# A change to a kernel

A Trainium2 kernel in Tile. Each change is traced through the code before it is run; then its result is given, and at the end why.

## The inputs

From the reference program:

~~~python
D_MODEL = 1024
BATCH = 1
SEQ = 512
DEPTH = 2
F32 = jnp.float32
NEG = -1e30
LN_EPS = 1e-5
RMS_EPS = 1e-6
DN_ALPHA = (2.0 * DEPTH) ** 0.25
DN_BETA = (8.0 * DEPTH) ** -0.25
A_HEADS = 4
A_DK = 128
A_DV = 128
A_CHUNK = 64
A_KW = A_HEADS * A_DK
A_VW = A_HEADS * A_DV
B_WIDTH = 512
B_GROUP = 16
B_GROUPS = B_WIDTH // B_GROUP
B_STATE = 64
DT_MIN = 1e-3
DT_MAX = 1e-1
HEAD_DIM = 64
C_HEADS = 8
C_KV = 2
WINDOW = 128
D_HEADS = 8
D_KV = 2
MOBA_BLOCK = 256
MOBA_TOPK = 3
MOBA_QCHUNK = 64
C_QW = C_HEADS * HEAD_DIM
C_KVW = C_KV * HEAD_DIM
D_QW = D_HEADS * HEAD_DIM
D_KVW = D_KV * HEAD_DIM
EV_IN = 2 * A_KW + 2 * A_VW + B_WIDTH
EV_MIX = A_VW + B_WIDTH
OD_IN = C_QW + 2 * C_KVW + D_QW + 2 * D_KVW
OD_MIX = C_QW + D_QW
N_GROUPS = 4
EXP_PER_GROUP = 4
N_EXPERTS = N_GROUPS * EXP_PER_GROUP
EXP_HIDDEN = 256
EXP_TOPK = 2
kernel_name = 'hybrid_hgrn2_s5_swa_moba_hmoe'
~~~

The reference program's inputs, by name, type and shape:

~~~text
x: float32 [1, 512, 1024]
hgrn_lb_logits: float32 [3, 512]
ev_w_in: float32 [1, 1024, 2560]
ev_a_norm: float32 [1, 512]
ev_s5_a_re: float32 [1, 32, 64]
ev_s5_a_im: float32 [1, 32, 64]
ev_s5_log_dt: float32 [1, 32]
ev_s5_b_re: float32 [1, 32, 64, 16]
ev_s5_b_im: float32 [1, 32, 64, 16]
ev_s5_c_re: float32 [1, 32, 16, 64]
ev_s5_c_im: float32 [1, 32, 16, 64]
ev_s5_d: float32 [1, 512]
ev_s5_w_glu: float32 [1, 512, 1024]
ev_w_out: float32 [1, 1024, 1024]
od_w_in: float32 [1, 1024, 1536]
od_sinks: float32 [1, 8]
od_w_out: float32 [1, 1024, 1024]
ln1_g: float32 [2, 1024]
ln1_b: float32 [2, 1024]
moe_w_group: float32 [2, 1024, 4]
moe_b_group: float32 [2, 4]
moe_w_expert: float32 [2, 1024, 16]
moe_b_expert: float32 [2, 16]
moe_w_gate_up: float32 [2, 16, 1024, 512]
moe_w_down: float32 [2, 16, 256, 1024]
ln2_g: float32 [2, 1024]
ln2_b: float32 [2, 1024]
~~~

## The kernel

This version passes the check below. Parts that the changes do not touch are left out, as marked.

~~~python
from contextlib import ExitStack
import concourse.bass as bass
import concourse.tile as tile
from concourse import mybir
from concourse.masks import make_identity
F32 = mybir.dt.float32
F32R = mybir.dt.float32r
BF = mybir.dt.bfloat16
I32 = mybir.dt.int32
U8 = mybir.dt.uint8
AF = mybir.ActivationFunctionType
ALU = mybir.AluOpType
AX = mybir.AxisListType
PSUM = bass.MemoryType.PSUM
DRAM = bass.MemoryType.DRAM
MUL, ADD, SUB = ALU.mult, ALU.add, ALU.subtract
L = 512
D = 1024
KD = D // 128
NT = L // 128
ALPHA = 4.0 ** 0.25
NEXP = 16
NOV = 7
NTILE = NEXP + NOV
NUNIT = 13
AHEAD = 6
HGY = 7
PSP = ()
YB = 1, 2, 2, 3, 2
NTMP = 64
NPREP = 8
NFIRST = 4
SPT = 1
PRE = 3
# ... lines 35 to 40 stand in the diff
    return slice(i * n, (i + 1) * n)
def weave(main, *sides):
    wait = [0] * len(sides)
    done = [False] * len(sides)
    def poke(i):
        while wait[i] <= 0 and not done[i]:
            try:
                wait[i] = next(sides[i])
            except StopIteration:
                done[i] = True
    for _ in main:
        for i in range(len(sides)):
            wait[i] -= 1
            poke(i)
    for i in range(len(sides)):
        for _ in (sides[i] if not done[i] else ()):
            pass
def run_all(gen):
    for _ in gen:
        pass
class Ops:
    def __init__(self, alloc):
        self.alloc, self.ops = alloc, []
    def __call__(self, fn, *ins, out=None):
        self.ops.append([fn, ins, out, None])
        return len(self.ops) - 1
    def emit(self):
        ops = self.ops
        n = len(ops)
        ids = lambda o: [i for i in o[1] if isinstance(i, int)]
        height = [1] * n
        for k in reversed(range(n)):
            for i in ids(ops[k]):
                height[i] = max(height[i], height[k] + 1)
        ready, t = {}, 0.0
        left = set(range(n))
        while left:
            can = [(max([ready[i] for i in ids(ops[k])], default=0.0), k) for k in left
                   if all(i in ready for i in ids(ops[k]))]
            now = max(t, min(can)[0])
            k = max((k for a, k in can if a <= now), key=lambda k: (height[k], -k))
            fn, ins, out, _ = ops[k]
            o = ops[k][3] = self.alloc() if out is None else out
            fn(o, *[ops[i][3] if isinstance(i, int) else i for i in ins])
            left.remove(k)
            t = now + 1.0
            ready[k] = now + 2.6
            yield 1
class Stream:
    def __init__(self, T):
        self.T, self.units, self.hl = T, [], {}
        self.nl = self.ns = self.inx = 0
        self.raw = {}
        self.ahead_split, self.ahead_load, self.limit = 3, 2, None
        self.pool = lambda c: False
    def add(self, load, extra=False):
        self.units.append((load, extra))
        return 2 * (len(self.units) - 1)
    def load_upto(self, u, extra=True):
        lim = len(self.units) if self.limit is None else self.limit
        while self.nl < min(u + 1, lim):
# ... lines 102 to 104 left out
            t = T.rx.tile([128, 2048], F32, name="rx") if ex else T.unit(F32)
# ... lines 106 to 109 left out
    def split_upto(self, c):
        lim = 2 * (len(self.units) if self.limit is None else self.limit)
        while self.ns < min(c + 1, lim):
            u, h = divmod(self.ns, 2)
            self.load_upto(u + self.ahead_load)
            t = self.T.unit(F32R).rearrange("p (s f) -> p s f", s=2)
            src = self.raw[u][0][:, blk(h, 1024)]
            self.T.hilo(src, t[:, 0], t[:, 1], self.pool(self.ns))
            self.hl[self.ns] = t
            if h == 1:
                self.inx -= self.raw.pop(u)[1]
            self.ns += 1
    def get(self, c, ahead=None):
        self.split_upto(c + (self.ahead_split if ahead is None else ahead))
        t = self.hl.pop(c)
        return t[:, 0], t[:, 1]
class Trunk:
# ... lines 127 to 134 left out
        self.st = Stream(self)
# ... lines 136 to 138 left out
    def acc(self):
        return self.ps.tile([128, 512], F32, name="acc", bufs=4)
# ... lines 141 to 144 left out
    def unit(self, dt):
        return self.up.tile([128, 2048], dt, name="u")
    def unit4(self, dt=F32R):
        return self.unit(dt).rearrange("p (k t) -> p k t", k=4)
    def hilo(self, src, hi, lo, pool=False):
        self.nc.scalar.copy(hi, src)
        (self.nc.gpsimd if pool else self.nc.vector).tensor_sub(lo, src, hi)
    def mm3(self, ps, ah, al, bh, bl, start, stop):
        nc = self.nc
        nc.tensor.matmul(ps, ah, bh, start=start, stop=False)
        nc.tensor.matmul(ps, ah, bl, start=False, stop=False)
        nc.tensor.matmul(ps, al, bh, start=False, stop=stop)
# ... lines 157 to 161 left out
    def consts(self):
# ... lines 163 to 170 left out
        self.x2d = self.dr.tile([L, D], F32, name="x2d")
# ... lines 172 to 203 left out
    def lnparams(self, g, b):
        nc = self.nc
        gt = self.mo.tile([128, D], F32, name="lng", bufs=1)
        bt = self.mo.tile([128, D], F32, name="lnb", bufs=1)
# ... lines 208 to 211 left out
        V = self.nc.vector
        t = lambda nm, dt=F32: pool.tile([128, n], dt, name="rq" + nm, bufs=4)
        h, m, y = t("h"), t("m"), t("i", I32)
        V.tensor_scalar(h, var, eps, 0.5, op0=ADD, op1=MUL)
# ... lines 216 to 226 left out
    def rsqrt(self, var, n, pool, eps=1e-5):
        z = pool.tile([128, n], F32, name="rqy", bufs=4)
        run_all(self.rsqrt_steps(z, var, n, pool, eps))
        return z
    def ln_stats(self, st, r, h):
        self.nc.vector.bn_stats(st[:, h, :], r[:, blk(h, 512)])
    def ln_center(self, st, r, mv):
        nc = self.nc
        nc.vector.bn_aggr(mv, st)
        for h in range(2):
            s = blk(h, 512)
            nc.vector.scalar_tensor_tensor(r[:, s], r[:, s], mv[:, 0:1], self.lnp[0][:, s], op0=SUB, op1=MUL)
    def ln_scale(self, r, rs, how):
        nc = self.nc
        for h, e in enumerate(how):
            s = blk(h, 512)
            if e == "V":
                nc.vector.scalar_tensor_tensor(r[:, s], r[:, s], rs, self.lnp[1][:, s], op0=MUL, op1=ADD)
            else:
                nc.scalar.activation(r[:, s], r[:, s], AF.Copy, scale=rs)
                nc.gpsimd.tensor_add(r[:, s], r[:, s], self.lnp[1][:, s])
    def plan(self):
        I, st, nc = self.I, self.st, self.nc
        sp = nc.sync
        def rows4(w, r0, c0, n=4, cols=512):
            def f(t):
                sp.dma_start(t.rearrange("p (k f) -> p k f", k=n),
                             w[r0:r0 + n * 128, c0:c0 + cols].rearrange("(k p) f -> p k f", p=128))
            return f
        c = self.c = {}
        def group(name, w, c0):
            c[name] = st.add(rows4(w, 0, c0))
            st.add(rows4(w, 512, c0))
        w = I["ev_w_in"][0]
        group("v", w, 1024)
        group("u", w, 2048)
        group("q", w, 0)
        group("f", w, 512)
        group("g", w, 1536)
        w = I["ev_s5_w_glu"][0]
        c["glu"] = st.add(rows4(w, 0, 0, 2, 1024))
        st.add(rows4(w, 256, 0, 2, 1024))
        w = I["ev_w_out"][0]
        for h in range(2):
            c[f"wo0{h}"] = st.add(rows4(w, 512, h * 512))
            st.add(rows4(w, 0, h * 512))
        def experts(layer):
            gu, dn = I["moe_w_gate_up"][layer], I["moe_w_down"][layer]
            c[f"moe{layer}"] = 2 * len(st.units)
            def unit(f):
                st.add(f, extra=True)
            unit(rows4(gu[0], 0, 0))
            for e in range(NEXP):
                unit(rows4(gu[e], 512, 0))
                if e + 1 < NEXP:
                    unit(rows4(gu[e + 1], 0, 0))
                unit(rows4(dn[e], 0, 0, 2, 1024))
        experts(0)
        self.end0 = len(st.units)
        w = I["od_w_in"][0]
        def kv(u):
            def f(t):
                v = t.rearrange("p (k m f) -> p k m f", k=4, m=2)
                for m in range(2):
                    sp.dma_start(v[:, :, m, :], I["od_w_in"][0][u * 512:(u + 1) * 512, 768 * m + 512:768 * m + 768]
                                 .rearrange("(k p) f -> p k f", p=128))
            return f
        c["kv"] = st.add(kv(0))
        st.add(kv(1))
        group("qc", w, 0)
        group("qd", w, 768)
        w = I["od_w_out"][0]
        def od_rows(m, h):
            def f(t):
                v = t.rearrange("p (k f) -> p k f", k=4)
                for b in range(2):
# ... lines 303 to 311 stand in the diff
    def chunk(self, c, ahead=None):
        hi, lo = self.st.get(c, ahead)
        f = lambda t: t.rearrange("p (k f) -> p k f", k=2)
        return f(hi), f(lo)
    def tok(self, c0, evac, sel):
        ac = [self.acc() for _ in range(4)]
        for c in range(4):
            hi, lo = self.chunk(c0 + c)
            for j in range(4):
                for kk in range(2):
                    k = 2 * c + kk
                    ah, al = self.xk(k, sel(j))
                    self.mm3(ac[j], ah, al, hi[:, kk], lo[:, kk], k == 0, k == 7)
                if c == 3:
                    evac(j, ac[j])
                yield
    def feat(self, c0, evac):
        ac = [self.acc() for _ in range(4)]
        for c in range(4):
            hi, lo = self.chunk(c0 + c)
            for j in range(4):
                for kk in range(2):
                    k = 2 * c + kk
                    bh, bl = self.xk(k, ALL)
                    self.mm3(ac[j], hi[:, kk, blk(j)], lo[:, kk, blk(j)], bh, bl, k == 0, k == 7)
                if c == 3:
                    evac(j, ac[j])
                yield
    def new_xT(self):
        self.xh = [self.unit4() for _ in range(2)]
        self.xl = [self.unit4() for _ in range(2)]
    def put_xT(self, src, tt):
        for h in range(2):
            self.hilo(self.transpose4(src, h), self.xh[h][:, :, blk(tt)], self.xl[h][:, :, blk(tt)])
    def even(self, x):
        nc, tc, I = self.nc, self.tc, self.I
        with ExitStack() as es:
            pj = es.enter_context(tc.tile_pool(name="pj", bufs=1))
            e5 = es.enter_context(ExitStack())
            self.s5 = e5.enter_context(tc.tile_pool(name="s5", bufs=1))
            self.new_xT()
            xr = [self.unit(F32) for _ in range(2)]
            rows = [xr[tt // 2][:, blk(tt % 2, 1024)] for tt in range(NT)]
            self.st.pool = lambda i: i in PSP
            self.s5_first()
            for tt in range(NT):
                nc.sync.dma_start(rows[tt], x[blk(tt), :])
                if tt == 0:
                    self.st.load_upto(0)
            self.st.load_upto(1)
            self.consts2()
            self.s5_loads()
            self.s5_clear()
            V = pj.tile([128, NT, 512], F32, name="V")
            U = pj.tile([128, 16, 4, 2, 16], F32, name="U")
            F = pj.tile([128, 4, 512], F32, name="F")
            Q = pj.tile([128, 4, 512], F32, name="Q")
            G = pj.tile([128, NT, 512], F32, name="G")
            c = self.c
            def steps(gen, n):
                i = 0
                for _ in gen:
# ... lines 374 to 377 left out
            for _ in range(NFIRST):
                next(prep)
            def values():
                ac = [self.acc() for _ in range(4)]
                def mm(j, W, k):
                    ah, al = self.xk(k, blk(j))
                    self.mm3(ac[j], ah, al, W[0][:, k % 2], W[1][:, k % 2], k == 0, k == 7)
                self.put_xT(rows[0], 0)
                W = [self.chunk(c["v"] + i, 1 - i) for i in range(2)]
                for j in range(NT):
# ... lines 388 to 390 left out
                    for k in range(4):
                        mm(j, W[k // 2], k)
                    yield 1
                for i in range(2, 4):
                    W = self.chunk(c["v"] + i)
                    for j in range(NT):
                        for k in range(2 * i, 2 * i + 2):
                            mm(j, W, k)
# ... lines 399 to 401 left out
            weave(values(), prep)
# ... lines 403 to 412 left out
            weave(self.tok(c["u"], put_u, lambda j: slice(j, None, 4)), tabs)
            def main():
                yield from self.feat(c["q"], lambda j, a: nc.scalar.activation(Q[:, j, :], a, AF.Silu))
                yield from self.feat(c["f"], lambda j, a: nc.scalar.activation(F[:, j, :], a, AF.Sigmoid))
                decay = self.hgrn_f(F, Q, pj)
                for _ in self.tok(c["g"], lambda j, a: nc.scalar.activation(G[:, j, :], a, AF.Silu), lambda j: blk(j)):
                    next(decay, None)
                    yield
                run_all(decay)
# ... lines 422 to 424 left out
            weave(main(), side())
            e5.close()
            self.hg = es.enter_context(tc.tile_pool(name="hg", bufs=1))
            weave(self.glu(), self.hgrn_main(V, G))
            self.hgrn_out_prep(V)
            self.wo_start(0)
            weave(self.wo_k(0, 0, (0, 1)), self.hgrn_out(V, G))
            run_all(self.wo_k(0, 0, (2, 3)))
    def hgrn_bounds(self, pj):
        nc, s5 = self.nc, self.s5
        V, lg = nc.vector, self.lbl
# ... lines 436 to 448 left out
    def hgrn_f(self, F, Q, pj):
        nc, V = self.nc, self.nc.vector
        A, B = [self.unit(F32).rearrange("p (h t) -> p h t", h=4) for _ in range(2)]
# ... lines 452 to 472 left out
    def hgrn_main(self, V, G):
# ... lines 474 to 484 left out
        for i in range(2):
            a = hg.tile([128, 4, 128], F32, name=f"atm{i}")
            nc.gpsimd.memset(a, 0.0)
            atm.append(a)
            k = hg.tile([128, 2, 4, 128], F32, name=f"ktz{i}")
            nc.gpsimd.memset(k, 0.0)
            ktz.append(k)
# ... lines 492 to 494 left out
        for h in range(4):
            z = hg.tile([128, 128], F32, name=f"S{h}", bufs=3)
            nc.gpsimd.memset(z, 0.0)
            S.append(z)
# ... lines 499 to 514 left out
        for tt in range(NT):
            k, a = ktz[tt % 2], atm[tt % 2]
            prev = []
            for hh in range(2):
# ... lines 519 to 523 left out
                for c in range(2):
                    for h in (2 * hh, 2 * hh + 1):
                        if c == 0:
                            prev.append([S[h]])
                        else:
                            prev[h].append(S[h])
# ... lines 530 to 550 left out
    def hgrn_out_prep(self, O):
# ... lines 552 to 554 left out
        self.rsm = self.rsqrt(msf, 16, hg, 1e-6).rearrange("p (a b) -> p a b", a=NT)
        self.yh, self.yl = self.unit4(), self.unit4()
    def hgrn_out(self, O, G):
        nc = self.nc
        for tt in range(NT):
# ... lines 560 to 564 left out
        for tt in range(NT):
# ... lines 566 to 568 left out
            self.hilo(tp.rearrange("p (j t) -> p j t", j=4), self.yh[:, :, blk(tt)], self.yl[:, :, blk(tt)])
            yield 1
    def s5_first(self):
        nc, s5, I = self.nc, self.s5, self.I
        self.a16 = []
        for nm in ("re", "im"):
            t = s5.tile([16, 2, 64], F32, name="a" + nm)
            nc.sync.dma_start(t, I["ev_s5_a_" + nm][0].rearrange("(g r) p -> r g p", g=2))
            self.a16.append(t)
        self.ld = s5.tile([16, 2], F32, name="ld")
        nc.sync.dma_start(self.ld, I["ev_s5_log_dt"][0].rearrange("(g r) -> r g", g=2))
    def s5_loads(self):
# ... lines 581 to 589 left out
        for nm in ("re", "im"):
# ... lines 591 to 593 left out
            self.cn.append(cn)
# ... lines 595 to 617 left out
    def s5_transposes(self):
# ... lines 619 to 624 left out
        for i in range(2):
# ... lines 626 to 630 left out
            self.C.append(c)
    def s5_prep(self):
        nc, s5, I = self.nc, self.s5, self.I
        V = nc.vector
# ... lines 635 to 647 left out
        def tt(a, b, op, out=None):
# ... lines 649 to 703 left out
        at = lambda i: [w[:, :, i - 1] for w in self.pw]
        o = at(1)
# ... lines 706 to 711 left out
        a2 = cmul(a1, a1, at(2))
        cmul(a2, a1, at(3))
        cmul(a2, a2, at(4))
# ... lines 715 to 719 left out
        self.e = [(kept(), kept()) for _ in range(7)]
# ... lines 721 to 724 left out
    def s5_inner(self):
# ... lines 726 to 729 left out
        for nm, x, y, op in (("re", self.fr, self.fi, SUB), ("im", self.fi, self.fr, ADD)):
# ... lines 731 to 734 left out
            self.Bb.append(o)
# ... lines 736 to 738 left out
    def s5_tables(self):
        V, s5 = self.nc.vector, self.s5
        Tc, Ts = [self.unit(F32).rearrange("p (r c) -> p r c", r=16) for _ in range(2)]
# ... lines 742 to 788 left out
    def s5_batches(self, U):
# ... lines 790 to 794 left out
        for q in range(4):
# ... lines 796 to 798 left out
            for i in range(2):
# ... lines 800 to 804 left out
                Vm.append(v)
# ... lines 806 to 827 left out
            for i in range(2):
# ... lines 829 to 831 left out
                dps.append(d.rearrange("p (r c) -> p r c", r=4))
# ... lines 833 to 858 left out
            Vv.tensor_add(Y[:, ps], Y[:, ps], yp.rearrange("c (r l f) -> c r l f", r=4, l=4))
            yield YB[4]
        self.Y = Y
    def glu_prep(self, U):
        nc = self.nc
        Y = self.Y
        Yg = self.unit4(F32)
        for l in range(4):
            nc.scalar.activation(Yg[:, l].rearrange("c (g r n) -> c r g n", g=2, n=16),
                                 Y[:, :, l].rearrange("c r (g n) -> c r g n", g=2), AF.Gelu_apprx_tanh)
        yield 2
        self.gh, self.gl = self.unit4(), self.unit4()
        for fb in range(4):
            tp = self.tp()
            for l in range(4):
                nc.tensor.transpose(tp[:, blk(l)], Yg[:, l, blk(fb)], self.idf)
            v = lambda t: t[:, fb, :].rearrange("p (c l) -> p l c", l=4)
            self.hilo(tp.rearrange("p (l c) -> p l c", l=4), v(self.gh), v(self.gl))
            yield 1
    def glu(self):
        nc = self.nc
        W = [self.st.get(self.c["glu"] + k, 3 - k) for k in range(4)]
        self.zh, self.zl = self.unit4(), self.unit4()
        for fb in range(4):
            z = []
            for half in range(2):
                a = self.acc()
                s = blk(4 * half + fb)
                for k in range(4):
                    self.mm3(a, W[k][0][:, s], W[k][1][:, s], self.gh[:, k, :], self.gl[:, k, :], k == 0, k == 3)
                z.append(a)
                yield
            if fb == 1:
                self.st.split_upto(self.c["glu"] + 4)
            sg = self.hg.tile([128, 512], F32, name="sg", bufs=2)
            nc.scalar.activation(sg, z[1], AF.Sigmoid)
            zz = self.hg.tile([128, 512], F32, name="zz", bufs=2)
            nc.vector.tensor_mul(zz, z[0], sg)
            self.hilo(zz, self.zh[:, fb, :], self.zl[:, fb, :])
    def wo_start(self, layer):
        self.wacc = [self.acc() for _ in range(NT)]
    def mixk(self, layer, i):
        first = layer == 0
        h, l = (self.zh, self.zl) if (i < 4) == first else (self.yh, self.yl)
        return h[:, i % 4, :], l[:, i % 4, :]
    def wo_k(self, layer, h, chunks):
        for c in chunks:
            hi, lo = self.chunk(self.c[f"wo{layer}{h}"] + c)
            for tt in range(NT):
                for kk in range(2):
                    i = 2 * c + kk
                    mh, ml = self.mixk(layer, i)
                    self.mm3(self.wacc[tt], mh[:, blk(tt)], ml[:, blk(tt)], hi[:, kk], lo[:, kk], i == 0, i == 7)
                yield
    def wo_finish(self, layer, x):
        nc, mo, I = self.nc, self.mo, self.I
        V = nc.vector
# ... lines 916 to 922 stand in the diff
        nc.gpsimd.dma_start(wg, I["moe_w_group"][layer].rearrange("(p k) e -> p k e", p=128))
        nc.gpsimd.dma_start(we, I["moe_w_expert"][layer].rearrange("(p k) e -> p k e", p=128))
        self.lnparams(I["ln1_g"][layer], I["ln1_b"][layer])
        b8 = mo.tile([128, KD], F32, name="b8", bufs=1)
        nc.gpsimd.dma_start(b8, I["ln1_b"][layer].rearrange("(p k) -> p k", p=128))
        bb = mo.tile([128, 20], F32, name="bb", bufs=1)
        nc.gpsimd.dma_start(bb[:, 0:4], I["moe_b_group"][layer].rearrange("(o e) -> o e", o=1).to_broadcast([128, 4]))
        nc.gpsimd.dma_start(bb[:, 4:20], I["moe_b_expert"][layer].rearrange("(o e) -> o e", o=1).to_broadcast([128, 16]))
        for t in self.xg:
            nc.gpsimd.memset(t, 0.0)
        nc.gpsimd.tensor_copy(wr[:, :, 0:4], wg)
        nc.gpsimd.tensor_copy(wr[:, :, 4:20], we)
        wb = mo.tile([128, KD, 20], F32, name="wb", bufs=1)
# ... lines 936 to 948 stand in the diff
        lpv = lp[:, 0:80].rearrange("p (a e) -> p a e", e=20)
# ... lines 950 to 965 stand in the diff
                nc.tensor.transpose(tp[:, blk(j)], res[tt][:, 4 * h + j::8], self.idf)
            nc.scalar.copy(xt1[tt // 2][:, tt % 2, 4 * h:4 * h + 4], tp.rearrange("p (j t) -> p j t", j=4))
        def store(tt):
            self.ln_scale(res[tt], rs[tt], "GG")
            nc.scalar.dma_start(self.x1d[blk(tt), :], res[tt])
            self.dump(f"x1_{layer}_{tt}", res[tt])
            ax = mo.tile([128, D], F32, name="row", bufs=6)
            nc.scalar.mul(ax, res[tt], ALPHA)
            return lambda: nc.scalar.dma_start(self.yd[blk(tt), :], ax)
        def logits(tt, ks):
            for k in ks:
                nc.tensor.matmul(lpv[:, tt, :], xt1[tt // 2][:, tt % 2, k], wr[:, k, :], start=k == 0, stop=k == KD - 1)
            if ks[-1] == KD - 1:
                V.scalar_tensor_tensor(lg[:, tt, :], lpv[:, tt, :], rs[tt], bb, op0=MUL, op1=ADD)
        def side():
            yield 10
            for k in range(KD):
                nc.tensor.matmul(lp[:, 80:100], self.onesf, wb[:, k, :], start=k == 0, stop=k == KD - 1)
                if k % 2:
                    yield 1
            V.tensor_add(bb, bb, lp[:, 80:100])
            for tt in range(NT):
                trans(tt, 0)
                yield 1
                trans(tt, 1)
                yield 1
                if tt < 2:
                    store(tt)()
                if tt == SPT:
                    st.load_upto(first // 2 + PRE, False)
                    st.pool, st.ahead_load = lambda i: True, 0
                    st.split_upto(first + NSP)
                    st.pool = lambda i: (i - first) % 6 == 3
                yield 1
                for k in range(0, KD, 2):
                    logits(tt, (k, k + 1))
                    yield 1
                yield 1
        weave(main(), side())
        starts = store(2), store(3)
        st.load_upto(first // 2 + EARLY, False)
        st.ahead_load = AHEAD
        self.dump(f"lg{layer}", lg)
        return lg, lambda: [f() for f in starts]
    def odd(self):
        nc, tc, I, c = self.nc, self.tc, self.I, self.c
        with ExitStack() as es:
            at = self.at = es.enter_context(tc.tile_pool(name="at", bufs=1))
            idb = at.tile([128, 128], BF, name="idb")
            nc.vector.tensor_copy(idb, self.idf)
            mf = at.tile([128, 256], F32, name="mf")
            nc.gpsimd.memset(mf, 0.0)
            nc.gpsimd.affine_select(out=mf[:, 0:128], in_=mf[:, 0:128], compare_op=ALU.is_gt, fill=-1e31, base=0,
                                    pattern=[[1, 128]], channel_multiplier=-1)
            nc.gpsimd.affine_select(out=mf[:, 128:256], in_=mf[:, 128:256], compare_op=ALU.is_ge, fill=-1e31, base=0,
                                    pattern=[[-1, 128]], channel_multiplier=1)
            mk = at.tile([128, 256], BF, name="mk")
            nc.gpsimd.tensor_copy(mk, mf)
            sk = at.tile([128, 8], F32, name="sk")
            nc.gpsimd.dma_start(sk, I["od_sinks"].to_broadcast([128, 8]))
            self.idb, self.mk, self.sk = idb, mk, sk
            self.QS = at.tile([128, 16, 512], F32R, name="QS")
            self.KH = at.tile([128, 2, 2, 512], F32R, name="KH")
            self.KL = at.tile([128, 2, 2, 512], F32R, name="KL")
            self.VH = at.tile([128, NT, 2, 128], F32R, name="VH")
            self.VL = at.tile([128, NT, 2, 128], F32R, name="VL")
            self.keys()
            def put_q(m):
                def f(j, a):
                    for b in range(2):
                        q = self.QS[:, 8 * m + 2 * j + b, :]
                        o, p = blk(b, 64), blk(1 - b, 64)
                        nc.scalar.copy(q[o], a[o])
# ... lines 1039 to 1049 stand in the diff
        st.pool = lambda c: False
        st.load_upto(c["kv"] // 2 + 1)
    def odd_start(self):
        st, c = self.st, self.c
        self.W = [self.chunk(c["kv"] + i, 3 - i) for i in range(4)]
        st.load_upto(c["qc"] // 2 + 1)
        self.new_xT()
        self.vacc = [self.acc()[:, 0:256].rearrange("p (m f) -> p m f", m=2) for _ in range(NT)]
    def kvw(self, k, m, s):
        return [t.rearrange("p k (m f) -> p k m f", m=2)[:, k % 2, m, s] for t in self.W[k // 2]]
    def odd_token(self, tt, r):
        self.nc.sync.dma_start(self.x2d[blk(tt), :], r)
        self.put_xT(r, tt)
        for k in range(KD):
            ah, al = self.xk(k, blk(tt))
            self.mm3(self.vacc[tt], ah, al, *self.kvw(k, ALL, slice(128, 256)), k == 0, k == 7)
    def keys(self):
        nc = self.nc
        for tt in range(NT):
            self.hilo(self.vacc[tt], self.VH[:, tt], self.VL[:, tt])
        for m in range(2):
            ka = self.sd()
            for k in range(KD):
                bh, bl = self.xk(k, ALL)
                self.mm3(ka, *self.kvw(k, m, slice(0, 128)), bh, bl, k == 0, k == 7)
            for g in range(2):
                o, p = blk(g, 64), blk(1 - g, 64)
                kh, kl = self.KH[:, m, g, :], self.KL[:, m, g, :]
                nc.scalar.copy(kh[o], ka[o])
                nc.vector.tensor_sub(kl[o], ka[o], kh[o])
                nc.scalar.copy(kh[p], ka[o])
                nc.vector.tensor_sub(kl[p], ka[o], kh[o])
    def attention(self):
        jobs = [(m, tt, g, p) for m in range(2) for tt in range(NT) for g in range(2) for p in range(2)]
        n = len(jobs)
        st = {}
        for i in range(n + 5):
            if i < n:
                st[i] = {}
                self.att_scores(jobs[i], st[i])
            if 1 <= i <= n:
                self.att_sum(jobs[i - 1], st[i - 1])
            if i < n:
# ... lines 1093 to 1102 stand in the diff
                self.att_exp(jobs[i], st[i])
            yield 1
    def att_scores(self, job, d):
        nc, at = self.nc, self.at
        m, tt, g, p = job
        k0 = max(0, tt - 1) if m == 0 else 0
        W = (tt + 1 - k0) * 128
        mask = self.mk[:, 256 - W:256] if m == 0 else self.mk[:, 128:256]
        mw = mask.shape[-1]
        st = at.tile([128, 6, 2], F32, name="st", bufs=4)
        one = W <= 256
        bank = None
        S = []
        for x in range(2):
            if bank is None or not one:
                bank = self.acc()
            o = bank[:, x * W:(x + 1) * W] if one else bank[:, :W]
            q = self.QS[:, 8 * m + 4 * g + 2 * p + x, blk(tt)]
            ks = slice(k0 * 128, (tt + 1) * 128)
            nc.tensor.matmul(o, q, self.KH[:, m, g, ks], start=True, stop=False)
            nc.tensor.matmul(o, q, self.KL[:, m, g, ks], start=False, stop=False)
            nc.tensor.matmul(o[:, W - mw:W], self.idb, mask, start=False, stop=True)
            S.append(o)
        if one:
            nc.vector.reduce_max(st[:, 0, :], bank[:, :2 * W].rearrange("p (i k) -> p i k", i=2), axis=AX.X)
        else:
            for x in range(2):
                nc.vector.reduce_max(st[:, 0, x:x + 1], S[x], axis=AX.X)
        d.update(S=S, st=st, W=W, k0=k0)
    def att_shift(self, job, d):
        nc, st = self.nc, d["st"]
        m, tt, g, p = job
        if m == 0:
            s2 = self.sk[:, 4 * g + 2 * p:4 * g + 2 * p + 2]
            nc.vector.scalar_tensor_tensor(st[:, 1, :], st[:, 0, :], 0.125, s2, op0=MUL, op1=ALU.max)
            nc.vector.tensor_scalar(st[:, 3, :], st[:, 1, :], -1.0, None, op0=MUL)
            nc.vector.tensor_sub(st[:, 2, :], s2, st[:, 1, :])
        else:
            nc.vector.tensor_scalar(st[:, 3, :], st[:, 0, :], -0.125, None, op0=MUL)
    def att_exp(self, job, d):
        nc, st, W = self.nc, d["st"], d["W"]
        P = d["P"] = self.at.tile([128, 2, 512], F32, name="P", bufs=5)
        for x in range(2):
            nc.scalar.activation(P[:, x, :W], d["S"][x], AF.Exp, scale=0.125, bias=st[:, 3, x:x + 1],
                                 accum_out=st[:, 4, x:x + 1])
        if job[0] == 0:
            nc.scalar.activation(st[:, 2, :], st[:, 2, :], AF.Exp)
    def att_sum(self, job, d):
        nc, st = self.nc, d["st"]
        if job[0] == 0:
            nc.vector.tensor_add(st[:, 4, :], st[:, 4, :], st[:, 2, :])
        nc.vector.reciprocal(st[:, 5, :], st[:, 4, :])
    def att_norm(self, job, d):
        nc, st, W, P = self.nc, d["st"], d["W"], d["P"]
        nc.vector.tensor_scalar(P[:, 0, :W], P[:, 0, :W], st[:, 5, 0:1], None, op0=MUL)
        nc.gpsimd.tensor_scalar(P[:, 1, :W], P[:, 1, :W], st[:, 5, 1:2], None, op0=MUL)
    def att_transpose(self, job, d):
        nc, P, nk = self.nc, d["P"], d["W"] // 128
        d["pt"] = []
        for b0 in range(0, nk, 2):
# ... lines 1163 to 1167 left out
            pt = self.at.tile([128, 2, 512], F32R, name="pt", bufs=4)
            self.hilo(tp[:, :nb * 256], pt[:, 0, :nb * 256], pt[:, 1, :nb * 256])
            d["pt"].append(pt)
    def att_values(self, job, d):
        m, tt, g, p = job
        po = d["po"] = self.sd()[:, :256]
        nk = d["W"] // 128
        for kb in range(nk):
            pt, b = d["pt"][kb // 2], kb % 2
            self.mm3(po, self.VH[:, d["k0"] + kb, m, :], self.VL[:, d["k0"] + kb, m, :],
                     pt[:, 0, blk(b, 256)], pt[:, 1, blk(b, 256)], kb == 0, kb == nk - 1)
    def att_out(self, job, d):
        m, tt, g, p = job
        hs = blk(g, 64)
        dh, dl = (self.yh, self.yl) if m == 0 else (self.zh, self.zl)
        v = lambda t: t[hs, 2 * p:2 * p + 2, blk(tt)]
        self.hilo(d["po"][hs, :].rearrange("p (i q) -> p i q", i=2), v(dh), v(dl), OUTP)
    def router(self, layer, lg):
        nc, mo = self.nc, self.mo
        V = nc.vector
        n = [0]
        def t(shape, dt=F32):
            n[0] += 1
            return mo.tile([128] + shape, dt, name=f"r{n[0]}", bufs=1)
# ... lines 1192 to 1201 left out
        V.tensor_reduce(gm, gl, axis=AX.X, op=ALU.max)
        V.tensor_tensor(e1, el, b16(M[:, 0]), op=ALU.is_lt)
        V.tensor_tensor(eg, gl, b4(gm), op=ALU.is_lt)
        V.scalar_tensor_tensor(e1, e1, 100.0, io16, op0=MUL, op1=ADD)
        V.scalar_tensor_tensor(eg, eg, 100.0, io4, op0=MUL, op1=ADD)
        V.tensor_reduce(M[:, 2], e1, axis=AX.X, op=ALU.min)
        V.tensor_reduce(gi, eg, axis=AX.X, op=ALU.min)
        V.tensor_tensor(e1, e1, b16(M[:, 2]), op=ALU.is_equal)
        V.tensor_tensor(eg, eg, b4(gi), op=ALU.is_equal)
# ... lines 1211 to 1215 left out
        V.scalar_tensor_tensor(ex, ex, 100.0, io16, op0=MUL, op1=ADD)
        V.tensor_reduce(M[:, 3], ex, axis=AX.X, op=ALU.min)
        V.tensor_mul(M, M, eg.unsqueeze(1).to_broadcast([128, 4, NT, 4]))
        V.reduce_sum(S, M, axis=AX.X)
# ... lines 1220 to 1233 left out
        V.tensor_tensor_scan(f2(inc), f2(self.rm8), f2(E), 0.0, op0=MUL, op1=ADD)
        V.tensor_tensor(P, inc, E, op=SUB)
# ... lines 1236 to 1246 left out
        V.tensor_scalar(ov, cnt, 128.5, None, op0=ALU.is_gt)
        V.tensor_scalar(fl, x, RINT, -RINT, op0=ADD, op1=ADD)
        V.scalar_tensor_tensor(ov, cnt, 256.5, ov, op0=ALU.is_gt, op1=ADD)
        V.scalar_tensor_tensor(pm, fl, -128.0, pos, op0=MUL, op1=ADD)
        V.scalar_tensor_tensor(ov, cnt, 384.5, ov, op0=ALU.is_gt, op1=ADD)
# ... lines 1252 to 1255 left out
        V.tensor_tensor_scan(io, self.one16, ov, 0.0, op0=MUL, op1=ADD)
        gp = t([NT])
        V.reduce_sum(gp, ge, axis=AX.X)
# ... lines 1259 to 1262 left out
        V.tensor_scalar(w, d, 1.0, None, op0=ADD)
# ... lines 1264 to 1266 left out
        V.scalar_tensor_tensor(z, be, 15.0, eidq, op0=ADD, op1=SUB)
# ... lines 1268 to 1272 left out
        V.scalar_tensor_tensor(z, fl, 0.5, z, op0=ALU.is_gt, op1=MUL)
# ... lines 1274 to 1311 left out
    def xgT(self, s):
        xt = self.unit(F32R).rearrange("p (s k t) -> p s k t", s=2, k=8)
# ... lines 1314 to 1317 left out
    def gate_up(self, hp, xt, c, hi, lo):
        for kk in range(2):
            k = 2 * c + kk
            self.mm3(hp, xt[:, 0, k], xt[:, 1, k], hi[:, kk], lo[:, kk], k == 0, k == 7)
    def hidden(self, s, hp):
        nc, mo = self.nc, self.mo
        sl = mo.tile([128, 256], F32, name="sl")
        nc.scalar.activation(sl, hp[:, 0:256], AF.Silu)
        hh = mo.tile([128, 256], F32, name="hh")
        nc.vector.scalar_tensor_tensor(hh, hp[:, 256:512], self.gate[:, s:s + 1], sl, op0=MUL, op1=MUL)
        return hh
    def hiddenT(self, hh):
# ... lines 1330 to 1332 left out
        ht = self.mo.tile([128, 2, 256], F32R, name="ht")
        self.hilo(tp[:, :256], ht[:, 0], ht[:, 1])
        return ht
    def down(self, s, ht, W):
        nc, mo = self.nc, self.mo
        ys = mo.tile([128, D], F32, name="row", bufs=6)
        yp = [self.acc() for _ in range(2)]
        for k in range(2):
            hi, lo = W(k)
            for c in range(2):
                cs = blk(c, 512)
                self.mm3(yp[c], ht[:, 0, blk(k)], ht[:, 1, blk(k)], hi[:, cs], lo[:, cs], k == 0, k == 1)
# ... lines 1345 to 1348 left out
    def moe(self, layer, lg, start, before, after, finish):
        nc, tc, mo, I = self.nc, self.tc, self.mo, self.I
        st = self.st
        c = self.c[f"moe{layer}"]
        router = self.router(layer, lg)
        run_all(router)
# ... lines 1355 to 1359 left out
        st.split_upto(c + 4)
        xt = self.xgT(0)
        start()
        hp = self.acc()
        for q in range(2):
            self.gate_up(hp, xt, q, *self.chunk(c + q))
        c += 2
        for e in range(NEXP):
            for q in range(2, 4):
                self.gate_up(hp, xt, q, *self.chunk(c))
                c += 1
                if q == 2 and e == 2:
                    self.lnparams(I["ln2_g"][layer], I["ln2_b"][layer])
# ... lines 1373 to 1380 left out
            if e + 1 < NEXP:
                hp = self.acc()
                for q in range(2):
                    self.gate_up(hp, xt, q, *self.chunk(c))
# ... lines 1385 to 1388 left out
        gu, dn = I["moe_w_gate_up"][layer], I["moe_w_down"][layer]
        def load(o, u):
            r = self.rx.tile([128, 2048], F32, name="rx") if u < 2 else self.unit(F32)
# ... lines 1392 to 1398 left out
        def part(r, i, pool=False):
            t = self.unit(F32R).rearrange("p (s f) -> p s f", s=2)
# ... lines 1401 to 1403 left out
        def overflow(o, r0, W, xt):
            s = NEXP + o
            if o == 0:
                r0 = load(0, 0)
                W = [part(r0, i) for i in range(2)]
# ... lines 1409 to 1412 left out
            W += [part(r1, 2), part(r1, 3), part(r2, 4, True), part(r2, 5)]
            hp = self.acc()
            for i in range(4):
                self.gate_up(hp, xt, i, *[W[i][:, j].rearrange("p (k f) -> p k f", k=2) for j in range(2)])
# ... lines 1417 to 1422 left out
            Wd = W[4:]
            if o + 1 < NOV:
                W = [part(r0, i) for i in range(2)]
            self.down(s, ht, lambda k: (Wd[k][:, 0], Wd[k][:, 1]))()
            return r0, W, xt
# ... lines 1428 to 1432 left out
        mv = mo.tile([128, NT, 2], F32, name="bnmv4", bufs=1)
        for tt in range(NT):
            r = mo.tile([128, D], F32, name="row", bufs=6)
            nc.sync.dma_start(r, self.yd[blk(tt), :])
            rows.append(r)
        after()
        V = nc.vector
        rs = mo.tile([128, NT], F32, name="lnrs", bufs=1)
        nm = mo.tile([128, NT], F32, name="lnnm", bufs=1)
        g, b = self.lnp
        lo, hi = blk(0, 512), blk(1, 512)
        sts = [mo.tile([128, 2, 6], F32, name="bnst", bufs=4) for _ in range(NT)]
        def stats(tt):
            for h in range(2):
                self.ln_stats(sts[tt], rows[tt], h)
                yield 1
            V.bn_aggr(mv[:, tt, :], sts[tt])
            yield 1
        def scale(q):
            s = blk(q, 2)
            yield from self.rsqrt_steps(rs[:, s], mv[:, s, 1], 2, mo)
            yield 1
            V.scalar_tensor_tensor(nm[:, s], mv[:, s, 0], -1.0, rs[:, s], op0=MUL, op1=MUL)
            yield 1
        def norm(tt):
            r = rows[tt]
            nc.scalar.activation(r[:, hi], r[:, hi], AF.Identity, scale=rs[:, tt:tt + 1], bias=nm[:, tt:tt + 1])
            nc.gpsimd.tensor_mul(r[:, hi], r[:, hi], g[:, hi])
            if tt < 2:
                nc.gpsimd.tensor_add(r[:, hi], r[:, hi], b[:, hi])
            V.scalar_tensor_tensor(r[:, lo], r[:, lo], mv[:, tt, 0:1], g[:, lo], op0=SUB, op1=MUL)
            yield 1
            V.scalar_tensor_tensor(r[:, lo], r[:, lo], rs[:, tt:tt + 1], b[:, lo], op0=MUL, op1=ADD)
            yield 1
            if tt >= 2:
                V.tensor_add(r[:, hi], r[:, hi], b[:, hi])
# ... lines 1469 to 1473 left out
        run_all(each(stats, 0, 1))
        weave(each(stats, 2, 3), scale(0))
        weave(each(norm, 0, 1), scale(1))
        run_all(each(norm, 2, 3))
    def run(self):
        nc, tc, I = self.nc, self.tc, self.I
        st = self.st
# ... lines 1481 to 1483 left out
        for layer in range(2):
            if layer == 0:
                st.ahead_split, st.ahead_load, st.limit = 3, 2, self.c["moe0"] // 2
# ... lines 1487 to 1489 left out
            with ExitStack() as em:
                self.mo = em.enter_context(tc.tile_pool(name="mo", bufs=2))
                self.rx = em.enter_context(tc.tile_pool(name="rxp", bufs=4))
                self.xg = []
                for i in range(4):
                    self.xg.append(self.mo.tile([128, D], F32, name=f"xg{i}", bufs=1))
                st.ahead_load = 4
                st.limit = self.end0 if layer == 0 else None
                lg = self.wo_finish(layer, x if layer == 0 else self.x2d)
                if layer == 0:
                    self.moe(layer, *lg, self.odd_load, self.odd_start, self.odd_token)
                else:
                    self.moe(layer, *lg, lambda: None, lambda: None, lambda tt, r: nc.sync.dma_start(self.out[0, blk(tt), :], r))
# ... lines 1503 to 1530 left out
~~~

## The check

Each version is built for the chip and then run in the instruction-level simulator with its race detector on. The run must end, and the outputs must be finite and agree with the reference within bounds. A version can fail by a data race, a semaphore race, a deadlock, NaN or inf, wrong values, a read of memory that it has not written, or a refusal by the build. The simulator fills memory that was never written with NaN and refuses most reads of bytes that still belong to an earlier tile. Tile gives a tile its slot at its first write; tiles of one tag take their slots in the order in which the code first writes them, while other ready work may be reordered; a deadlock over slots is found when the kernel is built.

## Change 1, to the kernel above

~~~diff
--- before.py
+++ after.py
@@ -35,6 +35,7 @@
 NSP = 2
 EARLY = 8
 OUTP = False
+QD0, QD1, WOY = 1, 1, 1
 RINT = 12582912.0
 ALL = slice(None)
 def blk(i, n=128):
@@ -303,9 +304,9 @@
                     r0 = m * 512 + b * 256
                     sp.dma_start(v[b * 64:(b + 1) * 64], I["od_w_out"][0][r0:r0 + 256, blk(h, 512)].rearrange("(i p) f -> p i f", p=64))
             return f
-        for h in range(2):
-            c[f"wo1{h}"] = st.add(od_rows(0, h))
-            st.add(od_rows(1, h))
+        for m in range(2):
+            c[f"wo1{m}"] = st.add(od_rows(m, 0))
+            st.add(od_rows(m, 1))
         experts(1)
     def xk(self, k, s):
         return self.xh[k // 4][:, k % 4, s], self.xl[k // 4][:, k % 4, s]
@@ -916,7 +917,8 @@
         res, mv, sts, rs = [], [], [], []
         for tt in range(NT):
             r = mo.tile([128, D], F32, name="row", bufs=6)
-            nc.scalar.dma_start(r, x[blk(tt), :])
+            if layer == 0:
+                nc.scalar.dma_start(r, x[blk(tt), :])
             res.append(r)
         wr = mo.tile([128, KD, 20], F32, name="wr", bufs=1)
         wg, we = [mo.tile([128, KD, n], F32, name="wr" + str(n), bufs=1) for n in (4, 16)]
@@ -936,13 +938,17 @@
         nc.gpsimd.tensor_mul(wb, wr, b8.unsqueeze(2).to_broadcast([128, KD, 20]))
         def resid(tt, h, a):
             s = blk(h, 512)
-            V.scalar_tensor_tensor(res[tt][:, s], res[tt][:, s], ALPHA, a, op0=MUL, op1=ADD)
+            if layer == 0:
+                V.scalar_tensor_tensor(res[tt][:, s], res[tt][:, s], ALPHA, a, op0=MUL, op1=ADD)
+            else:
+                V.tensor_add(res[tt][:, s], self.res[tt][:, s], a)
             self.ln_stats(sts[tt], res[tt], h)
         W = [self.chunk(self.c[f"wo{layer}1"] + c, 3 - c) for c in range(4)]
         for tt in range(NT):
             sts.append(mo.tile([128, 2, 6], F32, name="bnst", bufs=4))
             mv.append(mo.tile([128, 2], F32, name="bnmv", bufs=4))
-            resid(tt, 0, self.wacc[tt])
+            if layer == 0:
+                resid(tt, 0, self.wacc[tt])
         lg = mo.tile([128, NT, 20], F32, name="lg", bufs=1)
         xt1 = [self.unit(F32).rearrange("p (h j t) -> p h j t", h=2, j=8) for _ in range(2)]
         lp = self.sd()
@@ -950,16 +956,19 @@
         first, st = self.c[f"moe{layer}"], self.st
         def main():
             for tt in range(NT):
-                a = self.acc()
-                for i in range(8):
-                    mh, ml = self.mixk(layer, i)
-                    hi, lo = W[i // 2]
-                    self.mm3(a, mh[:, blk(tt)], ml[:, blk(tt)], hi[:, i % 2], lo[:, i % 2], i == 0, i == 7)
-                    if i == 7:
-                        resid(tt, 1, a)
-                        self.ln_center(sts[tt], res[tt], mv[tt])
-                        rs.append(self.rsqrt(mv[tt][:, 1:2], 1, mo))
-                    yield
+                for h in range(layer ^ 1, 2):
+                    a = self.acc()
+                    n = 8 if layer == 0 else 4
+                    for i in range(n):
+                        mh, ml = self.mixk(layer, 8 - n + i)
+                        hi, lo = W[i // 2 + 2 * h * layer]
+                        self.mm3(a, mh[:, blk(tt)], ml[:, blk(tt)], hi[:, i % 2], lo[:, i % 2], i == 0, i == n - 1)
+                        if i == n - 1:
+                            resid(tt, h, a)
+                            if h:
+                                self.ln_center(sts[tt], res[tt], mv[tt])
+                                rs.append(self.rsqrt(mv[tt][:, 1:2], 1, mo))
+                        yield
         def trans(tt, h):
             tp = self.tp()
             for j in range(4):
@@ -1039,11 +1048,51 @@
                         nc.vector.tensor_sub(q[p], a[o], q[o])
                 return f
             run_all(self.feat(c["qc"], put_q(0)))
-            run_all(self.feat(c["qd"], put_q(1)))
-            self.yh, self.yl, self.zh, self.zl = [self.unit4() for _ in range(4)]
-            run_all(self.attention())
-            self.wo_start(1)
-            run_all(self.wo_k(1, 0, range(4)))
+            self.yh, self.yl = self.unit4(), self.unit4()
+            weave(self.attention(), self.attention_side(put_q(1)))
+    def attention_side(self, put):
+        c, st = self.c, self.st
+        yield QD0
+        W = []
+        st.pool, st.ahead_load = lambda i: True, 1
+        for j in range(4):
+            a = self.acc()
+            for i in range(8):
+                if i % 2 == 0 and j == 0:
+                    W.append(self.chunk(c["qd"] + i // 2, min(1, 3 - i // 2)))
+                bh, bl = self.xk(i, ALL)
+                hi, lo = W[i // 2]
+                self.mm3(a, hi[:, i % 2, blk(j)], lo[:, i % 2, blk(j)], bh, bl, i == 0, i == 7)
+                if i == 7:
+                    put(j, a)
+                yield 1
+        del W
+        self.zh, self.zl = self.unit4(), self.unit4()
+        self.res = []
+        for q in range(2):
+            r = self.unit(F32).rearrange("p (a d) -> p a d", a=2)
+            self.nc.sync.dma_start(r, self.x2d[blk(q, 256), :].rearrange("(a p) d -> p a d", p=128))
+            self.res += [r[:, 0], r[:, 1]]
+        yield QD1
+        n = 0
+        for h in range(2):
+            W = [self.chunk(c["wo10"] + 2 * h + i, 1 - i) for i in range(2)]
+            for tt in range(NT):
+                a = self.acc()
+                for i in range(4):
+                    mh, ml = self.mixk(1, i)
+                    hi, lo = W[i // 2]
+                    self.mm3(a, mh[:, blk(tt)], ml[:, blk(tt)], hi[:, i % 2], lo[:, i % 2], i == 0, i == 3)
+                    if i == 3:
+                        r = self.res[tt][:, blk(h, 512)]
+                        self.nc.vector.scalar_tensor_tensor(r, r, ALPHA, a, op0=MUL, op1=ADD)
+                    n += 1
+                    yield 1 + n % 2 * WOY
+                if tt in (1, 2):
+                    st.split_upto(c["wo10"] + 2 * h + 1 + tt)
+        for i in range(2, 4):
+            yield 3
+            st.split_upto(c["wo11"] + i)
     def odd_load(self):
         st, c = self.st, self.c
         st.ahead_split, st.ahead_load, st.limit = 3, 2, c["moe1"] // 2
@@ -1093,10 +1142,12 @@
                 self.att_shift(jobs[i], st[i])
             if 1 <= i <= n:
                 self.att_norm(jobs[i - 1], st[i - 1])
+            yield 1
             if i >= 5:
                 self.att_out(jobs[i - 5], st.pop(i - 5))
             if 3 <= i <= n + 2:
                 self.att_transpose(jobs[i - 3], st[i - 3])
+            yield 1
             if 4 <= i <= n + 3:
                 self.att_values(jobs[i - 4], st[i - 4])
             if i < n:
~~~

### Trace

Step 1, inventory in diff order.
- Constants `QD0, QD1, WOY = 1, 1, 1`: delays for a side generator.
- `plan`: the four output-weight units of layer 1 are now ordered by m, then by column half h.
- `wo_finish`: layer 1 no longer loads `x` into `res`. `resid` adds `self.res` instead. The `self.wacc` use is for layer 0 only, and `main` loops over h.
- `odd`: `yh`, `yl` are taken before attention. The `qd` projection, the m=0 half of the output product and the residual move into `attention_side`, which touches tag "u", tag "acc", `QS`, `zh`, `zl` and `x2d`.
- `attention`: three yields per iteration instead of one.

Step 2, weight order. `c["wo10"]` now has chunks 0,1 = `od_rows(0, 0)` and 2,3 = `od_rows(0, 1)`. The side reads `c["wo10"] + 2 * h + i`, so rows m=0 and half h. `wo11` chunks 0,1 = m=1, half 0 and 2,3 = m=1, half 1. `W[i // 2 + 2 * h * layer]` gives 0,1 for h=0 and 2,3 for h=1. `mixk(1, i)` with i<4: `(i < 4) == first` is True == False, so it yields `yh`, the m=0 output. `mixk(layer, 8 - n + i)` for layer 1 gives 4..7, hence `zh`. The pairing is right. For layer 0, `range(1, 2)` gives h=1, n=8, offset 0: as before.

Step 3, operands. `V.tensor_add(res[tt][:, s], self.res[tt][:, s], a)` has one PSUM input, and so has the side's `scalar_tensor_tensor`. The Trainium skill's PSUM page allows VectorE one tensor input from PSUM. Each accumulation group starts with `i == 0` in its own `acc` tile and ends with its own stop. Legal.

Step 4, residual. `self.x2d` is written in `odd_token`, before `odd`. The rearrangement `(a p) d -> p a d` over `blk(q, 256)` gives tokens q*256 + a*128 + p, so list entry tt = 2q+a holds token tile tt. ALPHA is applied once in the side, and layer 1's `resid` only adds. `row` tiles are first written by that add. Closed.

Step 5, the weave clock. In `weave`, each main yield does `wait[i] -= 1`, then resumes the side while the wait is not positive. Main yield 1: wait is -1, and the side returns QD0=1. Main yield 2: wait is 0, and the first `qd` step (j=0, i=0) runs. Each of the 32 steps yields 1, so step s runs at main yield 1+s and the last at 33. At 34 `zh`, `zl` and the residual loads are issued and QD1=1 is returned. The first output step runs at 35.

Step 6, is `QS` for m=1 written in time? Job 16 is the first with m=1. Its `att_scores` runs at iteration 16, after main yield 48. `put(3, a)` is at 33. In time. `zh` is first used by `att_out` of job 16 at iteration 21, after yield 64, and the attribute exists from 34. In time.

Step 7, is `yh` written before the side reads it? Attention's iteration i makes yields 3i+1, 3i+2, 3i+3. `att_out(jobs[i - 5], ...)` lies between the first and the second, so it precedes yield 3i+2. The job index within m=0 is 4*tt+2*g+p. The write goes to `t[hs, 2 * p:2 * p + 2, blk(tt)]`, with `hs = blk(g, 64)`.
The side's delays are `1 + n % 2 * WOY`: 2, 1, 2, 1, thus 6 per token tile. Starts are tt=0 at 35, tt=1 at 41, tt=2 at 47, tt=3 at 53.
- tt=0: the last job is 3, iteration 8, before yield 26. Read at 35. Good.
- tt=1: job 7, iteration 12, before 38. Read at 41. Good.
- tt=2: feature blocks 0,1 need jobs 8 and 10, and job 10 is iteration 15, before 47. Read at 47 and 49. Blocks 2,3 need job 11, iteration 16, before 50. Read at 50 and 52. Good, with nothing to spare.
- tt=3: block 0 needs job 12 (iteration 17, before 53) and job 14 (g=1, p=0), iteration 19, between yields 58 and 59. The side reads `mh[:, blk(3)]` of block 0 at 53.
So at 53 partitions 64..127 of `yh[:, 0, 384:512]` have no writer in the code yet.

Step 8, recheck of that count. Are any delays omitted? `self.chunk` and `split_upto` do not yield. The h=0 loop has no other yield before tt=3. Twelve steps precede it: n runs 1..12, six odd with delay 2 and six even with delay 1, total 18, and 35+18=53. Main at yield 53 is in iteration 17 (3*17+2=53), where job 12 has just been output. Job 14's output is two iterations later. Block 1 at 55 has the same gap. Block 2 at 56 needs job 13 (iteration 18, before 56) and job 15 (iteration 20, before 62), also missing on the upper half. Block 3 at 58 likewise.

Step 9, could dependency tracking save it? Tile draws read-after-write edges from accesses already traced. A read traced before its write gets only a write-after-read edge, so the later `att_out` would wait on the matmul. The slice belongs to a tile newly taken by `self.yh, self.yl = self.unit4(), self.unit4()`, and no line fills it beforehand. The bytes in that slot are from a former "u" tile or never written. The matmul takes all 128 partitions of `mh[:, blk(tt)]`.

Step 10, slots. During `qd` the live "u" tiles are four x halves, `yh`, `yl`, up to four weight chunks and a few raw units. `ahead_load` drops to 1 and the split-ahead is `min(1, 3 - i // 2)`. The pool's size is in left-out lines, so no total can be formed. In "acc", the side holds one of 4 while attention takes one or two and frees them by `att_exp` in the same iteration, so no circular hold appears in the printed lines. After h=0, the h=1 reads begin at 59 with tt=0, and its tt=3 starts at 77, after 62. Sound.

Step 11, weighing. The weights, residual and PSUM use hold. The fault is in trace order, independent of schedule: token tile 3 of `yh`/`yl` is read by the h=0 output product before the g=1 heads write it. The simulator should refuse that read as bytes unwritten by this tile or still another tile's. A slot deadlock at build remains possible but nothing printed shows it, and NaN or wrong values would only be the later face of the same read. Forecast: a read of unwritten or foreign data.

Verdict before the run: it reads memory that it has not written, or goes out of bounds (chance of passing: 5 in 100).

### Result

The version read memory that it had not written, or went out of bounds.

~~~text
RuntimeError: Attempt to read data for sbuf tensor u_5734 (id: 875) accessed memory that's potentially conflicting with
  - u_5601 (line 147, 
~~~

## Trying a fix

Step 7 found it: `u_5734`, likely `yh`, is read while bytes still belong to `u_5601`, both tag "u"; line 147 is `unit`, and the message is cut after it. The repair owes token tile 3 six more yields; `QD1` delays every tile and keeps their spacing.

~~~diff
--- before.py
+++ after.py
@@ -36,5 +36,5 @@
 EARLY = 8
 OUTP = False
-QD0, QD1, WOY = 1, 1, 1
+QD0, QD1, WOY = 1, 7, 1
 RINT = 12582912.0
 ALL = slice(None)
~~~

With `QD1` at 7 the tiles start at 41, 47, 53 and 59. Tile 3 reads its blocks at 59, 61, 62 and 64; the writers precede 59 for blocks 0 and 1 and 62 for blocks 2 and 3, without slack. The h=1 half starts at 65, and the side ends near 95 of 111 yields. The order of "u" tiles is unchanged; only "acc" tiles interleave differently. A second hidden fault in left-out lines is the main risk. Chance of passing: 88 in 100.

The patched version passed the check.

The run confirms that 7 for `QD1` lets the version pass; the patched version was not run on a chip. The patch cures the fault: tile 3's reads are now traced after the writes that they need. Tiles 0 to 2 also wait six yields more, although their order already held. By the same count, setting `WOY` to 2 would also start tile 3 at yield 59, by wider spacing; that setting was not run.

## Why change 1 failed

The deciding rule comes from the code and the stated tracking of accesses in traced order: a read traced before its write gets no edge from that write. Before the change, `run_all(self.attention())` ended before `wo_k` was traced, so every `att_out` write preceded the output product's reads. A chip would be harmed too, since the matmuls would multiply stale bytes; not run there.

The trace in hindsight. The forecast was right, by the right cause. Step 7 decided it and step 8 confirmed it. Step 10 left the size of the "u" pool open because its line is left out. The failing run reached a simulated read, so the build found no slot deadlock in that version, and the patched version passed as well. Step 9's point that no later edge could help agrees with the message. The trace named no second fault, and the run of the patched version showed none.

To carry over. When a consumer is woven into its producer by yield counts, tabulate the trace position of every read against the last partial write it needs, including each partition half, through the last tile.
